# A change to a kernel

A Trainium2 kernel in Tile. Each change is traced through the code before it is run; then its result is given, and at the end why.

## The inputs

From the reference program:

~~~python
D_MODEL = 1024
BATCH = 1
SEQ = 512
DEPTH = 2
N_MIXERS = 2
N_SSD_LAYERS = (DEPTH + 1) // 2
N_HGRN_LAYERS = DEPTH // 2
SSD_EXPAND = 2
SSD_D_INNER = SSD_EXPAND * D_MODEL
SSD_HEAD_DIM = 64
SSD_N_HEADS = SSD_D_INNER // SSD_HEAD_DIM
SSD_N_GROUPS = 4
SSD_HEADS_PER_GROUP = SSD_N_HEADS // SSD_N_GROUPS
SSD_D_STATE = 128
SSD_CONV_WIDTH = 4
SSD_CHUNK = 128
SSD_BC_DIM = SSD_N_GROUPS * SSD_D_STATE
SSD_CONV_DIM = SSD_D_INNER + 2 * SSD_BC_DIM
SSD_IN_DIM = SSD_D_INNER + SSD_CONV_DIM + SSD_N_HEADS
HGRN_EXPAND = 128
HGRN_N_HEADS = D_MODEL // HGRN_EXPAND
HGRN_HEAD_V = D_MODEL // HGRN_N_HEADS
HGRN_CHUNK = 64
HGRN_IN_DIM = 4 * D_MODEL
D_FF = 4 * D_MODEL
PLE_DIM = 256
DEEPNORM_ALPHA = (2.0 * DEPTH) ** 0.25
DEEPNORM_BETA = (8.0 * DEPTH) ** -0.25
LN_EPS = 1e-5
RMS_EPS = 1e-5
kernel_name = "hybrid_ssd_hgrn2_deepnorm_trunk"
~~~

The reference program's inputs, by name, type and shape:

~~~text
x: float32 [1, 512, 1024]
p: float32 [2, 1, 512, 256]
ssd_w_in: float32 [1, 1024, 5152]
ssd_conv_w: float32 [1, 4, 3072]
ssd_conv_b: float32 [1, 3072]
ssd_dt_bias: float32 [1, 32]
ssd_a_log: float32 [1, 32]
ssd_d: float32 [1, 32]
ssd_norm_w: float32 [1, 2048]
ssd_w_out: float32 [1, 2048, 1024]
hgrn_w_in: float32 [1, 1024, 4096]
hgrn_lower_bounds: float32 [1, 1024]
hgrn_norm_w: float32 [1, 128]
hgrn_w_out: float32 [1, 1024, 1024]
ln_g: float32 [2, 2, 1024]
ln_b: float32 [2, 2, 1024]
mlp_w1: float32 [2, 1024, 4096]
mlp_w2: float32 [2, 4096, 1024]
ple_w_proj: float32 [2, 256, 1024]
ple_w_gate: float32 [2, 1024, 1024]
~~~

## The kernel

This version passes the check below. Parts that the changes do not touch are left out, as marked.

~~~python
from contextlib import ExitStack
import numpy as np
import concourse.bass as bass
from concourse import mybir
from concourse._compat import with_exitstack
F32 = mybir.dt.float32
F32R = mybir.dt.float32r
U8 = mybir.dt.uint8
AF = mybir.ActivationFunctionType
ALU = mybir.AluOpType
PSUM = bass.MemoryType.PSUM
P = 128
T = 512
NCH = 4
D = 1024
DI = 2048
NG = 4
FF = 4096
PLE = 256
ALPHA = 4.0 ** 0.25
EPS = 1e-5
LEAD = 100
RAWS = 3
FIRST = 1000
SOON = 40
TURN = 200
PERIODS = ("TTTTTTTT",) + 3 * ("TTQTQTQTQTQTQTQ",) + ("QQQQQQQ",)
SUMS = (150, 300, 300, 300)
JOBS = "q0 q1 v0 q2 q3 g0 q4 q5 v1 q6 q7 g1 o".split()
LEADIN = 6.0
GAPS = (6.0, 12.0, 9.0, 9.0), (11.0, 10.0, 10.0, 10.0), (12.0, 11.0, 11.0, 11.0), (10.0, 9.0, 5.0, 4.0), (4.0, 4.0, 5.0, 0.0)
CONSTS = dict(ident=P, triu=P, eps=1, convw=96, convb=24, dskip=16, snw=16, dtc=2, hlb=8, hnw=1)
@with_exitstack
def trunk(ctx: ExitStack, tc, a):
    nc = tc.nc
    pool = lambda name, bufs, **kw: ctx.enter_context(tc.tile_pool(name=name, bufs=bufs, **kw))
    cpool = pool("consts", 1)
    raws = pool("raws", RAWS)
    whip = pool("whip", 6)
    wlop = pool("wlop", 6)
    b8 = pool("b8", 9)
    accp = pool("accp", 1)
    w4 = pool("w4", 2)
    sm = pool("sm", 2)
    pad = pool("pad", 1)
    psj = pool("psj", 4, space=PSUM)
    pst = pool("pst", 1, space=PSUM)
    psy = pool("psy", 1, space=PSUM)
    psm = pool("psm", 1, space=PSUM)
    uid = [0]
    def nm(s):
        uid[0] += 1
        return f"{s}_{uid[0]}"
    def mk(p, shape, tag, dt=F32, **kw):
        return p.tile(list(shape), dt, tag=tag, name=nm(tag), **kw)
    def f32(t):
        return t.bitcast(F32)
    two = dict(cv=2, cm=2, cbm=2, pv=2)
    mlp = dict(r=8, blk=2, sg=2)
    bufs = dict(ssd=dict(two, xs=3, sz=3, btok=2, xdt=2, xw=2, ecs=2, ss=2), mlp0=mlp, hgrn=dict(qx=2, f=2, k=4, qo=2, qt=4, xc=2, gg=2, tot=4, sc=2, scd=2, btok=2), mlp1=mlp)
    phase = []
    def begin(name):
        if phase:
            phase[1].__exit__(None, None, None)
            phase.clear()
        phase.append(tc.tile_pool(name=name, bufs=1, reuse_waits="tile"))
        phase.append(phase[0].__enter__())
        phase.reverse()
        phase.append(bufs[name])
    def tmp(tag, shape, dt=F32):
        return mk(phase[0], shape, tag, dt, bufs=phase[2].get(tag, 1))
    def bank(p, tag):
        return mk(p, [P, T], tag)
    def bc(ap, axis, n):
        v = ap.unsqueeze(axis)
        shape = list(v.shape)
        shape[axis] = n
        return v.to_broadcast(shape)
    def unit(src, lead=LEAD):
        n = src.shape[1]
        with tc.high_priority(offset=lead):
            raw = mk(raws, [P, 1024], "raw")
            nc.sync.dma_start(raw[:, :n], src)
        return split(raw[:, :n], lead)
    def split(f, lead=LEAD):
        n = f.shape[1]
        with tc.high_priority(offset=lead):
            hi = mk(whip, [P, 1024], "whi", F32R)
            nc.scalar.copy(hi[:, :n], f)
            lo = mk(wlop, [P, 1024], "wlo", F32R)
            nc.vector.tensor_sub(lo[:, :n], f, f32(hi[:, :n]))
        return hi, lo
    def mm3(out, sh, sl, mh, ml, start, stop, **kw):
        nc.tensor.matmul(out, sh, mh, start=start, stop=False, **kw)
        nc.tensor.matmul(out, sh, ml, start=False, stop=False, **kw)
        nc.tensor.matmul(out, sl, mh, start=False, stop=stop, **kw)
    class Split:
        def __init__(self, n):
            self.hi = [mk(b8, [P, 4, T], "b8", F32R) for _ in range((n + 3) // 4)]
            self.lo = [mk(b8, [P, 4, T], "b8", F32R) for _ in range((n + 3) // 4)]
        def h(self, k, sl=slice(0, T)):
            return self.hi[k // 4][:, k % 4, sl]
        def l(self, k, sl=slice(0, T)):
            return self.lo[k // 4][:, k % 4, sl]
    def project(src, xs, ps, m=P, tok=slice(0, T)):
        hi, lo = src
        for k in range(8):
            c = slice(k * m, (k + 1) * m)
            mm3(ps[:m, tok], hi[:, c], lo[:, c], xs.h(k, tok), xs.l(k, tok), k == 0, k == 7)
    nc.gpsimd.memset(mk(pad, [P, 16], "pad"), 0.0)
    begin("ssd")
    acc = mk(accp, [P, NCH, D], "acc")
    zero = tmp("y", [P, P])
    with tc.high_priority(offset=FIRST + 100):
        nc.vector.memset(zero, 0.0)
        rest = bank(psm, "pm")
        for i in range(8):
            nc.tensor.matmul(rest[:, 0:P], zero, zero, start=True, stop=True)
    x_s = Split(8)
    early = [(mk(whip, [P, 4, 256], "whi", F32R), mk(wlop, [P, 4, 256], "wlo", F32R)) for _ in range(2)]
    with tc.high_priority(offset=FIRST):
        slots = [acc[:, k, 0:768] for k in range(4)]
        slots += [mk(w4, [P, 2, T], "ab"[k % 2]).rearrange("p a t -> p (a t)")[:, 0:768] for k in range(4)]
        for k in range(8):
            nc.sync.dma_start(slots[k], a["xw"][k])
            if k == 3:
                dtw = mk(raws, [P, 1024], "raw")
# ... lines 128 to 141 left out
    for name, n in CONSTS.items():
        cols[name] = cst[:, at : at + n]
        at += n
    ident, triu, eps = cols["ident"], cols["triu"], cols["eps"]
    convw = cols["convw"].rearrange("p (i k) -> p i k", k=4)
    convb, dskip, snw, hlb, hnw = (cols[n] for n in ("convb", "dskip", "snw", "hlb", "hnw"))
    dtc = cols["dtc"]
    ones_l = tmp("cm", [P, P])
    nc.gpsimd.memset(ones_l, 1.0)
    ones_s = mk(cpool, [P, 64], "ones_s")
    nc.gpsimd.memset(ones_s, 1.0 / 512)
    def ln_params(i):
        g = mk(w4, [P, D], "a")
        b = mk(w4, [P, D], "b")
        nc.sync.dma_start(g, a["ln"][2 * i : 2 * i + 1, :].to_broadcast([P, D]))
        nc.sync.dma_start(b, a["ln"][2 * i + 1 : 2 * i + 2, :].to_broadcast([P, D]))
        return g, b
    def layer_norm(c, gb, sums, junk):
        src = acc[:, c, :]
        mv = mk(sm, [P, 2], "lnmv")
        sd = mk(sm, [P, 1], "lnsd")
        if sums is None:
            st = mk(sm, [P, 2, 6], "lnst")
            for h in range(2):
                nc.vector.bn_stats(st[:, h, :], src[:, h * 512 : (h + 1) * 512])
            nc.vector.bn_aggr(mv, st.rearrange("p a b -> p (a b)"))
            nc.scalar.activation(sd, mv[:, 1:2], AF.Sqrt, bias=eps)
        else:
            nc.vector.tensor_scalar(mv[:, 0:1], sums[:, c, 0:1], sums[:, c, 1:2], -1.0 / D, ALU.add, ALU.mult)
            sq = mk(sm, [P, 2], "lnsq")
            for h in range(2):
                nc.scalar.activation(
# ... lines 174 to 176 left out
            nc.scalar.activation(sd, mv[:, 1:2], AF.Sqrt, scale=1.0 / D, bias=eps)
        rs = mk(sm, [P, 1], "lnrs")
        nc.vector.reciprocal(rs, sd)
        shift = ALU.subtract if sums is None else ALU.add
        nc.vector.scalar_tensor_tensor(src, src, mv[:, 0:1], gb[0], shift, ALU.mult)
        nc.vector.scalar_tensor_tensor(src, src, rs, gb[1], ALU.mult, ALU.add)
    def transpose_split(src, dst, c):
        sl = slice(c * P, (c + 1) * P)
        pts = bank(pst, "pt"), bank(psm, "pm")
        for q, pt in enumerate(pts):
            for j in range(4):
                k = 4 * q + j
                nc.tensor.transpose(pt[:, j * P : (j + 1) * P], src[:, k * P : (k + 1) * P], ident)
        for q, pt in enumerate(pts):
            v = pt.rearrange("p (j t) -> p j t", j=4)
            h = dst.hi[q][:, :, sl]
            with tc.high_priority(offset=TURN):
                nc.scalar.copy(h, v)
                nc.vector.tensor_sub(dst.lo[q][:, :, sl], v, f32(h))
    def out_part(units, n, xs, c, h, first, scale, last=False, sums=None):
        sl = slice(c * P, (c + 1) * P)
        ps = bank(psj, "pj")
        for k in range(n):
            hi, lo = units[k // 2]
            ks = slice((k % 2) * 512, (k % 2 + 1) * 512)
            mm3(ps, xs.h(k, sl), xs.l(k, sl), hi[:, ks], lo[:, ks], k == 0, k == n - 1)
        d = acc[:, c, h * 512 : (h + 1) * 512]
        with tc.high_priority(offset=SOON if last else 0):
            if scale is not None:
                nc.vector.scalar_tensor_tensor(d, ps, scale[:, c : c + 1], d, ALU.mult, ALU.add)
            elif sums is not None:
                nc.vector.tensor_tensor_reduce(d, ps, d, 1.0, 0.0, ALU.add, ALU.add, sums[:, c, h : h + 1])
            elif first:
                nc.vector.scalar_tensor_tensor(d, d, ALPHA, ps, ALU.mult, ALU.add)
            else:
                nc.vector.tensor_add(d, ps, d)
    def out_project(w, xs, first, after=None, turned=None, sums=None, scale=None):
        if after is not None:
            units = [unit(w[i]) for i in range(4)]
            for c in range(NCH):
                for h in range(2):
                    out_part(units[2 * h : 2 * h + 2], 4, xs, c, h, first, scale, True, sums)
                after(c)
                turned(c)
        else:
            for h in range(2):
                units = [unit(w[2 * h + i]) for i in range(2)]
                for c in range(NCH):
                    out_part(units, 4, xs, c, h, first, scale)
    def norm(i, junk=lambda: tmp("sg", [P, T])):
        gb = ln_params(i)
        h_s = Split(8)
        sums = mk(sm, [P, NCH, 2], "lnsum") if i else None
        def chunk(c):
            with tc.high_priority(offset=SOON if c < 2 or i % 2 == 0 else 0):
                layer_norm(c, gb, sums, junk)
        return h_s, chunk, lambda c: transpose_split(acc[:, c, :], h_s, c), sums
# ... lines 234 to 236 left out
        def put(name, f):
            hi, lo = blk[name][:, 0, ks, :], blk[name][:, 1, ks, :]
            nc.scalar.copy(hi, f)
            nc.vector.tensor_sub(lo, f, f32(hi))
# ... lines 241 to 251 left out
    def weight_sums(w, lead):
        t = [[None, None] for _ in range(4)]
        def load(i, u, src):
            t[i][u] = tmp("r", [P, 1024])
            nc.sync.dma_start(t[i][u], src)
# ... lines 257 to 267 left out
        return t
    def block_product(w, blk, lead, first, after=None, turns=None, sums=None):
        t1, t2, t3, t4 = weight_sums(w, lead)
        seen = set() if first else {(i, j) for i in range(2) for j in range(2)}
        banks = {}
        def product(x, f, name, start, i, j, turns=None):
            us = [split(v) if f in (t1, t2, t3, t4) else unit(v) for v in f]
            if start:
# ... lines 276 to 297 left out
            seen.add((i, j))
        p1 = lambda: product("a11", w[0][0], "x", True, 0, 0)
        p2 = lambda: product("a12", w[1][0], "z", True, 0, 0)
        p6 = lambda: product("s2", t2, "x", False, 1, 0)
        p7 = lambda: product("s3", t3, "y", True, 1, 1)
        p5 = lambda: product("s1", t1, "x", False, 1, 1)
        p4 = lambda: product("a22", t4, "y", False, 1, 0)
        p3 = lambda: product("s4", w[1][1], "x", False, 0, 1, turns)
        for f in (p1, p7, p6, p4, p5, p2, p3) if after else (p1, p2, p6, p7, p5, p4, p3):
            f()
            if after and f is p5:
                after(0), after(1)
            if after and f is p3:
                after(2), after(3)
            yield
    def mlp_and_gate(layer, h_s, last):
        w1, w2 = a[f"w1_{layer}"], a[f"w2_{layer}"]
        blocks = {}
        def hidden(g):
# ... lines 317 to 321 left out
            for p in range(2):
                tiles = [4 * (2 * g + r) + 2 * p + i for r in range(2) for i in range(2)]
                us = []
                if g == p == 0:
                    for m in tiles:
                        us.append((unit(w1[m]), bank(psj, "pj")))
                        project(us[-1][0], h_s, us[-1][1], tok=slice(0, 256))
                zs = []
                for r in range(2):
                    z = mk(w4, [P, 2, T], "ab"[r])
                    for i in range(2):
# ... lines 333 to 335 left out
                        else:
                            ps = bank(psj, "pj")
                            project(unit(w1[tiles[2 * r + i]]), h_s, ps)
                        nc.scalar.activation(z[:, i], ps, AF.Relu)
                        if i == 1:
                            nc.scalar.activation(z, z, AF.Square)
                            zs.append(z)
                            if r == 1:
                                half_blocks(blocks[g], *zs, p)
                        yield
        for g, period in enumerate(PERIODS):
            if g < 4:
                tiles = hidden(g)
            if g > 0:
# ... lines 350 to 357 left out
                w = [[[w2[8 * g - 8 + 4 * i + 2 * j + u] for u in range(2)] for j in range(2)] for i in range(2)]
                products = block_product(w, blocks.pop(g - 1), SUMS[g - 1], g == 1, *((after, lambda: turned(0), sums) if g == 4 else ()))
            for op in period:
                next(tiles if op == "T" else products)
        x_n = None if last else Split(8)
        late = []
        def turn(h, c):
            sl = slice(c * P, (c + 1) * P)
            pt = bank(pst, "pt")
            for j in range(4):
                nc.tensor.transpose(pt[:, j * P : (j + 1) * P], acc[:, c, h * 512 + j * P : h * 512 + (j + 1) * P], ident)
            v = pt.rearrange("p (j t) -> p j t", j=4)
            hh = x_n.hi[h][:, :, sl]
            nc.scalar.copy(hh, v)
            nc.vector.tensor_sub(x_n.lo[h][:, :, sl], v, f32(hh))
        pps = {}
        def proj(c, pu):
            pp = pps[c] = bank(*((psj, "pj") if c > 1 and pps else (psy, "py%d" % (c % 2))))
            for k in range(2):
                ks = slice(k * 512, (k + 1) * 512)
                mm3(pp, p_s[0][:, k, c * P : (c + 1) * P], p_s[1][:, k, c * P : (c + 1) * P], pu[0][:, ks], pu[1][:, ks], k == 0, k == 1)
        for h in range(2):
            pu = unit(a[f"wp_{layer}"][h])
            gu = [unit(a[f"wg_{layer}"][4 * h + j]) for j in range(4)]
            for c in range(NCH):
# ... lines 383 to 388 left out
                if h == 1:
                    proj(c, pu)
                pp = pps.pop(c)
                pg = bank(psj, "pj")
                sg = tmp("sg", [P, T])
                parts = 2 if last and h == 1 and c == NCH - 1 else 1
                for i in range(parts):
                    n = 512 // parts
                    if i:
                        pg = bank(psj, "pj")
                    cs = slice(i * n, (i + 1) * n)
                    for k in range(8):
                        ks = slice((k % 2) * 512 + i * n, (k % 2) * 512 + (i + 1) * n)
                        mh, ml = gu[k // 2][0][:, ks], gu[k // 2][1][:, ks]
                        mm3(pg[:, cs], h_s.h(k, sl), h_s.l(k, sl), mh, ml, k == 0, k == 7)
                        if h == 0 and c < 2 and k == 2:
                            turned(c + 2)
                    nc.scalar.activation(sg[:, cs], pg[:, cs], AF.Sigmoid)
# ... lines 407 to 409 left out
                    nc.vector.tensor_add(d, sg[:, cs], d)
                    if last:
                        nc.sync.dma_start(a["out"][c * P : (c + 1) * P, fs], d)
                while late:
                    late.pop(0)()
                if not last:
                    late.append(lambda h=h, c=c: turn(h, c))
        return x_n, late
    ps = bank(psj, "pj")
    first = [bank(psy, "py0"), bank(psy, "py1")]
    for k in range(8):
        if k == 6:
            for i in range(8):
                for c in range(NCH):
                    nc.tensor.matmul(
                        ps[32 * c : 32 * c + 32, 0:P],
                        dtw[:, 32 * i : 32 * i + 32],
                        slots[i][:, c * P : (c + 1) * P],
                        start=i == 0,
                        stop=i == 7,
                        skip_group_check=True,
                    )
        parts = [tuple(v[:, k % 4, i * P : (i + 1) * P] for v in early[k // 4]) for i in range(2)]
        if k == 0:
            for out, (hi, lo) in zip(first, parts):
                nc.tensor.matmul(out, hi, x_s.h(0), start=True, stop=False)
            for out, (hi, lo) in zip(first, parts):
                nc.tensor.matmul(out, lo, x_s.h(0), start=False, stop=False)
            for out, (hi, lo) in zip(first, parts):
                nc.tensor.matmul(out, hi, x_s.l(0), start=False, stop=False)
        else:
            for out, (hi, lo) in zip(first, parts):
                mm3(out, hi, lo, x_s.h(k), x_s.l(k), False, k == 7)
    row = lambda tag: tmp(tag, [P, P])
    dtb, alog = dtc[:, 0:1], dtc[:, 1:2]
    pre = ps[:, 0:P]
    ab = row("xs")
    nc.scalar.activation(ab, pre, AF.Abs, bias=dtb)
    nc.scalar.activation(ab, ab, AF.Exp, scale=-1.0)
    vb = row("sz")
    nc.vector.tensor_scalar(vb, pre, dtb, 0.0, ALU.add, ALU.max)
    up = row("cv")
    nc.vector.tensor_scalar_add(up, ab, 1.0)
    r1 = row("cbm")
    nc.vector.scalar_tensor_tensor(r1, up, -1.0, ab, ALU.add, ALU.subtract)
    ru = row("cbm")
    nc.vector.reciprocal(ru, up)
    nc.vector.tensor_mul(r1, r1, ru)
    nc.scalar.activation(up, up, AF.Ln)
    nc.vector.tensor_sub(up, up, r1)
    dt = row("xdt")
    nc.vector.tensor_add(dt, vb, up)
    ea = mk(cpool, [P, 1], "ea")
    nc.scalar.activation(ea, alog, AF.Exp)
    da = row("xs")
    nc.vector.tensor_scalar(da, dt, ea, -1.0, ALU.mult, ALU.mult)
    cs = row("y")
    nc.vector.tensor_tensor_scan(cs, ones_l, da, 0.0, ALU.mult, ALU.add)
    csd = a["csd"]
    for c in range(NCH):
        nc.sync.dma_start(csd[:, c * P : (c + 1) * P], cs[32 * c : 32 * c + 32, :])
    wt = row("sz")
    nc.scalar.activation(wt, cs, AF.Exp, scale=-1.0, bias=cs[:, P - 1 : P])
    nc.vector.tensor_mul(wt, wt, dt)
    def dt_tail():
        pt = bank(psm, "pm")
        for i, src in enumerate((dt, wt, cs)):
            nc.tensor.transpose(pt[:, i * P : (i + 1) * P], src, ident)
        t = mk(cpool, [P, 3, NCH, 32], "toks")
        nc.vector.tensor_copy(t, pt[:, : 3 * P].rearrange("p (i c h) -> p i c h", i=3, c=NCH))
        return [t[:, i] for i in range(3)]
    def conv_silu(ps, i, out):
        cv = tmp("cv", [P, T])
        nc.scalar.activation(cv, ps, AF.Identity, scale=convw[:, i, 3:4], bias=convb[:, i : i + 1])
        for k in range(3):
            d = 3 - k
            nc.vector.scalar_tensor_tensor(cv[:, d:], ps[:, : T - d], convw[:, i, k : k + 1], cv[:, d:], ALU.mult, ALU.add)
        nc.scalar.activation(out, cv, AF.Silu)
    wssd = a["wssd"]
    def projected(i):
        if i < 2:
            return first[i]
        ps = bank(psj, "pj")
        project(unit(wssd[i - 2]), x_s, ps)
        return ps
    def bc_group(g):
        bcm = []
        for which in range(2):
            ps = projected(10 * g + which)
            t = tmp(("bm", "cm")[which], [P, T])
            conv_silu(ps, 16 + 4 * which + g, t)
            bcm.append(t)
        return bcm
    def bc_prep(bcm, pt, spare):
        bm, cm = bcm
        for c in range(3):
            nc.tensor.transpose(pt[:, c * P : (c + 1) * P], bm[:, c * P : (c + 1) * P], ident)
        btok = tmp("btok", [P, 3, P])
        nc.scalar.copy(btok, pt[:, : 3 * P].rearrange("p (c n) -> p c n", c=3))
        pc = bank(psy, spare)
        for c in range(NCH):
            sl = slice(c * P, (c + 1) * P)
            nc.tensor.matmul(pc[:, sl], bm[:, sl], cm[:, sl], start=True, stop=True)
        cbm = tmp("cbm", [P, T])
        nc.vector.tensor_mul(
            cbm.rearrange("p (c l) -> p c l", c=NCH), pc.rearrange("p (c l) -> p c l", c=NCH), bc(triu, 1, NCH)
        )
        return btok, cbm, cm
    toks = []
    prep, live, decay = {}, {}, {}
    def x_part(j):
        ps = projected(10 * (j // 4) + 2 + 2 * (j % 4))
        xs = tmp("xs", [P, T])
        conv_silu(ps, j, xs)
        live[j] = [xs]
    def z_part(j):
        ps = projected(10 * (j // 4) + 3 + 2 * (j % 4))
        sz = tmp("sz", [P, T])
        nc.scalar.activation(sz, ps, AF.Silu)
        live[j].append(sz)
    def load_decay(j):
        csb = mk(w4, [P, 2, T], "a")
        nc.sync.dma_start(csb, bass.AP(tensor=csd.tensor, offset=csd.offset + 2 * j * T, ap=[[0, P], [T, 2], [1, T]]))
        decay[j] = csb
    def turn_x(j, pt):
        dt_tok, w_tok, cs_tok = toks
        xs = live[j][0]
        for c in range(NCH):
            nc.tensor.transpose(pt[:, c * P : (c + 1) * P], xs[:, c * P : (c + 1) * P], ident)
        hs = slice(2 * j, 2 * j + 2)
        ptv = pt.rearrange("p (c h q) -> p c h q", c=NCH, h=2)
        xw = tmp("xw", [P, 3, 2, 64])
        nc.vector.tensor_mul(xw, ptv[:, 0:3], bc(w_tok[:, 0:3, hs], 3, 64))
        xdt = tmp("xdt", [P, NCH, 2, 64])
        nc.vector.tensor_mul(xdt, ptv, bc(dt_tok[:, :, hs], 3, 64))
        live[j] += [xw, xdt]
    def decays(j):
        dt_tok, w_tok, cs_tok = toks
        csb = decay.pop(j)
        btok, cbm, cm = prep[j // 4]
        cd = mk(sm, [P, 2, NCH], "cd")
        nc.scalar.activation(cd, csb.rearrange("p h (c l) -> p h c l", c=NCH)[:, :, :, P - 1], AF.Exp)
        m = mk(w4, [P, 2, T], "b")
        for r in range(2):
            for c in range(NCH):
                sl = slice(c * P, (c + 1) * P)
                nc.vector.tensor_scalar(
                    m[:, r, sl], csb[:, r, sl], cs_tok[:, c, 2 * j + r : 2 * j + r + 1], 0.0, ALU.subtract, ALU.min
                )
        ecs = tmp("ecs", [P, 2, 3 * P])
        nc.scalar.activation(ecs, csb[:, :, P:], AF.Exp)
        nc.scalar.activation(m, m, AF.Exp)
        nc.vector.tensor_mul(m, m, bc(cbm, 1, 2))
        nc.vector.tensor_mul(ecs, ecs, bc(cm[:, P:], 1, 2))
        live[j] += [cd, m, ecs]
    def states(j):
        xs, sz, xw, xdt, cd, m, ecs = live[j]
        btok = prep[j // 4][0]
        pst_ = bank(psm, "pm")
        for c in range(3):
            nc.tensor.matmul(
                pst_[:, c * P : (c + 1) * P], btok[:, c, :], xw[:, c].rearrange("p h q -> p (h q)"), start=True, stop=True
            )
        pv = tmp("pv", [P, 3, 2, 64])
        stv = pst_[:, : 3 * P].rearrange("p (c h q) -> p c h q", c=3, h=2)
        with tc.high_priority(offset=LEAD + SOON):
            nc.vector.tensor_copy(pv[:, 0], stv[:, 0])
            for c in range(1, 3):
                nc.vector.tensor_mul(pv[:, c], pv[:, c - 1], bc(cd[:, :, c], 2, 64))
                nc.vector.tensor_add(pv[:, c], stv[:, c], pv[:, c])
        live[j].append(pv)
    def mixed(j):
        xs, sz, xw, xdt, cd, m, ecs, pv = live.pop(j)
        yd = bank(psy, "py%d" % (j % 2))
        for c in range(NCH):
            sl = slice(c * P, (c + 1) * P)
            for r in range(2):
                nc.tensor.matmul(yd[64 * r : 64 * r + 64, sl], xdt[:, c, r, :], m[:, r, sl], start=True, stop=c == 0)
            for r in range(2 if c else 0):
                nc.tensor.matmul(
                    yd[64 * r : 64 * r + 64, sl],
                    pv[:, c - 1, r, :],
                    ecs[:, r, (c - 1) * P : c * P],
                    start=False,
                    stop=True,
                )
        return yd, xs, sz
    ys, ss = {}, {}
    def finish(j, yd, xs, sz):
        g, i = j // 4, j % 4
        if i == 0:
            ys[g] = Split(4)
        y = tmp("y", [P, T])
        nc.vector.scalar_tensor_tensor(y, xs, dskip[:, j : j + 1], yd, ALU.mult, ALU.add)
        nc.vector.tensor_mul(y, y, sz)
        w = snw[:, j : j + 1]
        nc.scalar.activation(ys[g].h(i), y, AF.Copy, scale=w)
        nc.vector.scalar_tensor_tensor(ys[g].l(i), y, w, f32(ys[g].h(i)), ALU.mult, ALU.subtract)
        sq = tmp("ss" if i == 0 else "sq", [P, T])
        nc.scalar.activation(sq, y, AF.Square)
        if i == 0:
            ss[g] = sq
        else:
            nc.vector.tensor_add(ss[g], ss[g], sq)
    def rms_group(g, pr):
        for c in range(NCH):
            for r in range(0, P, 64):
                nc.tensor.matmul(
                    pr[r : r + 64, 64 * c : 64 * c + 64], ss[g][:, c * P + r : c * P + r + 64], ones_s, start=True, stop=True
                )
        ri = mk(sm, [P, NCH], "ri")
        nc.scalar.activation(ri, pr[:, : 64 * NCH].rearrange("p (c n) -> p c n", c=NCH)[:, :, 0], AF.Sqrt, bias=eps)
        nc.vector.reciprocal(ri, ri)
        return ri
    def pieces(g, ri):
        for h in range(2):
            units = [unit(a["wso"][4 * g + 2 * h + i]) for i in range(2)]
            for c in range(NCH):
                out_part(units, 4, ys[g], c, h, False, ri)
                yield
    outs = iter(())
    bcm = {}
    with tc.manual_schedule(engines={mybir.EngineType.PE}):
        for j in range(17):
            if j < 16:
                load_decay(j)
                if j % 4 == 0:
                    bcm[j // 4] = bc_group(j // 4)
                x_part(j)
            if j == 0:
                z_part(0)
                continue
            if j == 4:
                nc.sync.dma_start(acc, a["x"])
                for c in range(NCH):
                    nc.vector.tensor_scalar(acc[:, c, :], acc[:, c, :], ALPHA, None, ALU.mult)
            if j == 1:
                z_part(1)
                prep[0] = bc_prep(bcm[0], bank(pst, "pt"), "py0")
                toks.extend(dt_tail())
                turn_x(0, bank(psy, "py1"))
                decays(0)
                continue
            if j == 2:
                turn_x(1, bank(pst, "pt"))
                decays(1)
                states(0)
                z_part(2)
                states(1)
                finish(0, *mixed(0))
                turn_x(2, bank(pst, "pt"))
                decays(2)
                continue
            if j == 16:
                next(outs), next(outs)
            states(j - 1)
            done = mixed(j - 2)
            if j % 4 == 2 and j > 2:
                outs = pieces(j // 4 - 1, rms_group(j // 4 - 1, bank(psy, "py1")))
            finish(j - 2, *done)
            if j < 16:
                z_part(j)
                if j % 4 == 0:
                    prep[j // 4] = bc_prep(bcm[j // 4], bank(psm, "pm"), "py1")
                turn_x(j, bank(pst, "pt"))
                decays(j)
                next(outs, None), next(outs, None)
        next(outs)
        finish(15, *mixed(15))
        next(outs)
        for _ in outs:
            pass
    h_s, *after = norm(0)
    out_project(a["wso"][12:16], ys[3], False, *after, scale=rms_group(3, bank(psm, "pm")))
    begin("mlp0")
    x_s, late = mlp_and_gate(0, h_s, False)
    begin("hgrn")
    maskf = tmp("mf", [P, 32])
    nc.sync.dma_start(maskf, a["masks"][:, 0:32])
    masks = tmp("mu", [P, 112], U8)
    raw_masks = tmp("tot", [P, 256])
    nc.sync.dma_start(raw_masks[:, 0:112], a["masks"][:, 32:])
    nc.vector.tensor_copy(masks, raw_masks[:, 0:112])
    full = [tmp("sc", [P, NCH, P]) for _ in range(2)]
    for t in full:
        nc.gpsimd.memset(t, 0.0)
    lb0 = mk(cpool, [P, 8], "lb0")
    nc.vector.tensor_sub(lb0, hlb, hlb)
    nc.scalar.activation(lb0, lb0, AF.Exp)
    lbr = mk(cpool, [P, 8], "lbr")
    nc.vector.reciprocal(lbr, lb0)
    nc.vector.tensor_mul(lb0, lb0, lbr)
    lb = mk(cpool, [P, 8], "lb")
    nc.vector.tensor_sub(lb, lb0, lb0)
    lbc = mk(cpool, [P, 8], "lbc")
    nc.vector.tensor_scalar(lbc, lb, -1.0, 1.0, ALU.mult, ALU.add)
    def gated(i, which, by_chunk=False):
        name = "vg"[which]
        pair = [mk(w4, [P, NCH, 256], "ab"[which]) for _ in range(2 - i)]
        if i:
            if which == 0:
                made["last"] = mk(b8, [P, 2, NCH, 256], "b8")
            pair.append(made["last"][:, which])
        ps = {}
        def part(c, j, un):
            if j == 0:
                ps[c] = bank(psj, "pj")
            sl = slice(c * P, (c + 1) * P)
            for k in range(2):
                hi, lo = (v[:, k * 512 : (k + 1) * 512] for v in un)
                mm3(ps[c], x_s.h(2 * j + k, sl), x_s.l(2 * j + k, sl), hi, lo, j == k == 0, j == 3 and k == 1)
                yield 0.68
            if j == 3:
                for t, half in zip(pair, (0, 256)):
                    nc.scalar.activation(t[:, c, :], ps[c][:, half : half + 256], AF.Silu if which else AF.Copy)
        source = lambda j: unit(a["whvg"][8 * i + 4 * which + j])
# ... lines 726 to 730 left out
        else:
            for j in range(4):
                un = source(j)
                for c in range(NCH):
                    yield from part(c, j, un)
        made[name, 2 * i], made[name, 2 * i + 1] = pair
    def qf(h):
        ps = []
        for w in range(2):
            hi, lo = unit(a["whq"][2 * h + w])
            ps.append(bank(psj, "pj"))
            for k in range(8):
                c = slice(k * P, (k + 1) * P)
                mm3(ps[w], hi[:, c], lo[:, c], x_s.h(k), x_s.l(k), k == 0, k == 7)
                yield 0.68
            if w == 0:
                q = tmp("qx", [P, 32, 40])
                nc.scalar.copy(
                    q[:, :, 0:16].rearrange("p n (r j) -> p n r j", r=4), ps[0].rearrange("p (n j r) -> p n r j", n=32, r=4)
# ... lines 750 to 754 left out
        nc.scalar.activation(kk, ps[1], AF.Sigmoid, scale=-1.0)
        nc.scalar.activation(kk, kk, AF.Copy, scale=lbc[:, h : h + 1])
        made["q", h] = q, f, kk
    def out0():
        for h in range(2):
            units = [unit(a["who"][2 * h + i]) for i in range(2)]
            for c in range(NCH):
                sl = slice(c * P, (c + 1) * P)
                ps = bank(psj, "pj")
                for k in range(4):
                    hi, lo = units[k // 2]
# ... lines 766 to 770 left out
    def background():
        values = gated(0, 0, True)
        for _ in range(8):
            yield next(values)
        for f in late:
            f()
        for job in JOBS:
            i = int(job[1:] or 0)
            if job == "v0":
                yield from values
                continue
            yield from out0() if job == "o" else qf(i) if job[0] == "q" else gated(i, "vg".index(job[0]))
    made = {}
    bg = background()
    credit = [0.0]
    def need(*key):
        while key not in made:
            next(bg)
        return made[key]
    def fill(n):
        credit[0] += n
        while credit[0] > 0:
            n = next(bg, None)
            if n is None:
                return
            credit[0] -= n
    vec = nc.vector
    R = range(2)
    def scores(n):
        q, f, kk = zip(*(need("q", 2 * n + r) for r in R))
        own = lambda: [bank(psy, "py%d" % r) for r in R]
        groups = lambda t: t.rearrange("p (n j r) -> p n r j", n=32, r=4)
        rj = lambda t, r: t.rearrange("p n (r j) -> p n r j", r=r)
        fg = [groups(t) for t in f]
        small = [tmp("scd", [P, NCH, 32]) for r in R]
        for r in R:
            vec.tensor_mul(rj(q[r][:, :, 16:28], 3), rj(q[r][:, :, 4:16], 3), fg[r][:, :, 1:4, :])
# ... lines 808 to 810 left out
        def blocks(ps, base, n, moving):
            for r in R:
                for c in range(NCH):
                    for b in range(4):
                        ts = slice(128 * c + 32 * b, 128 * c + 32 * b + 32)
                        nc.tensor.matmul(
                            ps[r][32 * b : 32 * b + 32, base + n * c : base + n * c + n],
                            kk[r][:, ts],
                            moving(r, 4 * c + b),
                            start=True,
                            stop=True,
                        )
        def choose(view, at, psv):
            n = view.shape[3]
            m = masks[:, at : at + 8 * n].rearrange("p (g a b) -> p g a b", g=2, a=n)
            vec.copy_predicated(view, bc(m, 1, NCH), psv)
        pc = own()
        blocks(pc, 0, 80, lambda r, b: q[r][:, 2 * b : 2 * b + 2, :].rearrange("p n x -> p (n x)"))
        q4 = [tmp("qo", [P, 32, 28]) for r in R]
        tots = [tmp("tot", [P, 256]) for r in R]
        t4 = [t[:, 0:128] for t in tots]
        fr = [t.rearrange("p (n r) -> p n r", r=4) for t in f]
        for r in R:
            out = q4[r][:, :, 0:16].rearrange("p n (j r) -> p n r j", r=4)
            f0 = fg[r][:, :, 0, :]
            for i, (at, step) in enumerate(((0, 16), (28, 8))):
                for e in range(2):
                    vec.tensor_mul(out[:, :, 2 * i + e, :], q[r][:, :, at + step * e : at + step * e + 4], f0)
# ... lines 839 to 859 left out
        pc = own()
        blocks(pc, 0, 56, lambda r, b: q4[r][:, 2 * b : 2 * b + 2, :].rearrange("p n x -> p (n x)"))
        qt = [tmp("qt", [P, T]) for r in R]
# ... lines 863 to 888 left out
        xc = [tmp("xc", [P, NCH, 3, 32]) for r in R]
# ... lines 890 to 904 left out
        pc = [t.rearrange("p (c l) -> p c l", c=NCH) for t in own()]
# ... lines 906 to 918 left out
        tot = []
# ... lines 920 to 940 left out
        kk, qt, tot, small = made["tail", n]
        s = halves[n // 2]
        spare = lambda: [bank(pst, "pt"), bank(psm, "pm")]
        pt = spare()
# ... lines 945 to 993 left out
        pt = spare()
# ... lines 995 to 1019 left out
        for _ in bg:
# ... lines 1021 to 1041 left out
def _tiles_m(w):
    k, m = w.shape
    return np.ascontiguousarray(w.reshape(k // P, P, m // P, P).transpose(2, 1, 0, 3)).reshape(m // P, P, k)
def _tiles_g(w):
    k = w.shape[0]
    v = w.reshape(k // 512, 2, 2, P, 2, 512).transpose(0, 4, 1, 3, 2, 5)
    return np.ascontiguousarray(v).reshape(k // 128, P, D)
def _tiles_h(w):
    k = w.shape[0]
    v = w.reshape(k // 256, 2, P, 2, 512).transpose(3, 0, 2, 1, 4)
    return np.ascontiguousarray(v).reshape(k // 128, P, D)
def _cols(v):
    return np.ascontiguousarray(v.reshape(-1, P).T)
def _rows(v):
    return np.ascontiguousarray(v.reshape(-1, P, v.shape[1]).transpose(1, 0, 2))
def kernel(**inputs):
# ... lines 1058 to 1076 left out
    dtc = np.tile(np.stack([g["ssd_dt_bias"][0], g["ssd_a_log"][0]], axis=1), (4, 1))
# ... lines 1078 to 1111 left out
    for name, v in arrays.items():
        v = np.ascontiguousarray(v)
        feeds[f"in_{name}"] = v
        args[name] = nc.dram_tensor(f"in_{name}", v.shape, mybir.dt.from_np(v.dtype), kind="ExternalInput").ap()
    args["csd"] = nc.dram_tensor("csd", (32, T), F32).ap()
    args["out"] = nc.dram_tensor("out_0", (T, D), F32, kind="ExternalOutput").ap()
# ... lines 1118 to 1122 left out
~~~

## The check

Each version is built for the chip and then run in the instruction-level simulator with its race detector on. The run must end, and the outputs must be finite and agree with the reference within bounds. A version can fail by a data race, a semaphore race, a deadlock, NaN or inf, wrong values, a read of memory that it has not written, or a refusal by the build. The simulator fills memory that was never written with NaN and refuses most reads of bytes that still belong to an earlier tile. Tile gives a tile its slot at its first write; tiles of one tag take their slots in the order in which the code first writes them, while other ready work may be reordered; a deadlock over slots is found when the kernel is built. The race detector takes semaphore waits and drains, with what follows from them, as order. Queue order serves between TensorE's matmuls and transposes, except in the row-tile case below; on another engine it does not order a compute instruction's write after an earlier compute instruction's read, whatever the distance. It also counts as data races, when nothing orders them, two engines on one PSUM bank and 32-partition quadrant, reads included; two matmuls from different row tiles of one tiling mode into one bank and quadrant; and two Pool instructions in which different Q7 cores both read or both write the same 16 partitions, the cores being counted from each operand's start partition. A wait on an engine's compute instruction covers its earlier compute instructions. Most reads of SBUF or PSUM bytes last written under another tensor's name are refused, padding included.

## Change 1, to the kernel above

~~~diff
--- before.py
+++ after.py
@@ -55,9 +55,9 @@
         return p.tile(list(shape), dt, tag=tag, name=nm(tag), **kw)
     def f32(t):
         return t.bitcast(F32)
-    two = dict(cv=2, cm=2, cbm=2, pv=2)
+    two = dict(cv=2, cm=2)
     mlp = dict(r=8, blk=2, sg=2)
-    bufs = dict(ssd=dict(two, xs=3, sz=3, btok=2, xdt=2, xw=2, ecs=2, ss=2), mlp0=mlp, hgrn=dict(qx=2, f=2, k=4, qo=2, qt=4, xc=2, gg=2, tot=4, sc=2, scd=2, btok=2), mlp1=mlp)
+    bufs = dict(ssd=dict(two, xs=4, sz=4, xdt=2, ecs=2, ss=2), mlp0=mlp, hgrn=dict(qx=2, f=2, k=4, qo=2, qt=4, xc=2, gg=2, tot=4, sc=2, scd=2, btok=2), mlp1=mlp)
     phase = []
     def begin(name):
         if phase:
@@ -452,7 +452,7 @@
     nc.vector.tensor_scalar_add(up, ab, 1.0)
     r1 = row("cbm")
     nc.vector.scalar_tensor_tensor(r1, up, -1.0, ab, ALU.add, ALU.subtract)
-    ru = row("cbm")
+    ru = row("btok")
     nc.vector.reciprocal(ru, up)
     nc.vector.tensor_mul(r1, r1, ru)
     nc.scalar.activation(up, up, AF.Ln)
@@ -500,13 +500,12 @@
             conv_silu(ps, 16 + 4 * which + g, t)
             bcm.append(t)
         return bcm
-    def bc_prep(bcm, pt, spare):
+    def bc_prep(bcm, pt, pc):
         bm, cm = bcm
         for c in range(3):
             nc.tensor.transpose(pt[:, c * P : (c + 1) * P], bm[:, c * P : (c + 1) * P], ident)
         btok = tmp("btok", [P, 3, P])
         nc.scalar.copy(btok, pt[:, : 3 * P].rearrange("p (c n) -> p c n", c=3))
-        pc = bank(psy, spare)
         for c in range(NCH):
             sl = slice(c * P, (c + 1) * P)
             nc.tensor.matmul(pc[:, sl], bm[:, sl], cm[:, sl], start=True, stop=True)
@@ -516,7 +515,7 @@
         )
         return btok, cbm, cm
     toks = []
-    prep, live, decay = {}, {}, {}
+    prep, live, decay, pair = {}, {}, {}, {}
     def x_part(j):
         ps = projected(10 * (j // 4) + 2 + 2 * (j % 4))
         xs = tmp("xs", [P, T])
@@ -526,29 +525,39 @@
         ps = projected(10 * (j // 4) + 3 + 2 * (j % 4))
         sz = tmp("sz", [P, T])
         nc.scalar.activation(sz, ps, AF.Silu)
-        live[j].append(sz)
+        if j in live:
+            live[j].insert(1, sz)
+        return sz
     def load_decay(j):
         csb = mk(w4, [P, 2, T], "a")
         nc.sync.dma_start(csb, bass.AP(tensor=csd.tensor, offset=csd.offset + 2 * j * T, ap=[[0, P], [T, 2], [1, T]]))
         decay[j] = csb
-    def turn_x(j, pt):
+    def turn_pair(k, pts):
         dt_tok, w_tok, cs_tok = toks
-        xs = live[j][0]
-        for c in range(NCH):
-            nc.tensor.transpose(pt[:, c * P : (c + 1) * P], xs[:, c * P : (c + 1) * P], ident)
-        hs = slice(2 * j, 2 * j + 2)
-        ptv = pt.rearrange("p (c h q) -> p c h q", c=NCH, h=2)
-        xw = tmp("xw", [P, 3, 2, 64])
-        nc.vector.tensor_mul(xw, ptv[:, 0:3], bc(w_tok[:, 0:3, hs], 3, 64))
-        xdt = tmp("xdt", [P, NCH, 2, 64])
-        nc.vector.tensor_mul(xdt, ptv, bc(dt_tok[:, :, hs], 3, 64))
-        live[j] += [xw, xdt]
+        xw = tmp("xw", [P, 3, 2, 2, 64])
+        pair[k] = [xw, mk(sm, [P, 2, 2, NCH], "cd")]
+        for t, pt in enumerate(pts):
+            xs = live[2 * k + t][0]
+            for c in range(NCH):
+                nc.tensor.transpose(pt[:, c * P : (c + 1) * P], xs[:, c * P : (c + 1) * P], ident)
+        views = [pt.rearrange("p (c h q) -> p c h q", c=NCH, h=2) for pt in pts]
+        for t, v in enumerate(views):
+            j = 2 * k + t
+            nc.vector.tensor_mul(xw[:, :, t], v[:, 0:3], bc(w_tok[:, 0:3, 2 * j : 2 * j + 2], 3, 64))
+        for t, v in enumerate(views):
+            j = 2 * k + t
+            xdt = tmp("xdt", [P, NCH, 2, 64])
+            nc.vector.tensor_mul(xdt, v, bc(dt_tok[:, :, 2 * j : 2 * j + 2], 3, 64))
+            live[j].append(xdt)
     def decays(j):
         dt_tok, w_tok, cs_tok = toks
+        if j % 2 == 0:
+            cd = pair[j // 2][1]
+            for t in range(2):
+                last = decay[j + t].rearrange("p h (c l) -> p h c l", c=NCH)[:, :, :, P - 1]
+                nc.scalar.activation(cd[:, t], last, AF.Exp)
         csb = decay.pop(j)
         btok, cbm, cm = prep[j // 4]
-        cd = mk(sm, [P, 2, NCH], "cd")
-        nc.scalar.activation(cd, csb.rearrange("p h (c l) -> p h c l", c=NCH)[:, :, :, P - 1], AF.Exp)
         m = mk(w4, [P, 2, T], "b")
         for r in range(2):
             for c in range(NCH):
@@ -561,25 +570,25 @@
         nc.scalar.activation(m, m, AF.Exp)
         nc.vector.tensor_mul(m, m, bc(cbm, 1, 2))
         nc.vector.tensor_mul(ecs, ecs, bc(cm[:, P:], 1, 2))
-        live[j] += [cd, m, ecs]
-    def states(j):
-        xs, sz, xw, xdt, cd, m, ecs = live[j]
-        btok = prep[j // 4][0]
-        pst_ = bank(psm, "pm")
+        live[j] += [m, ecs]
+    def states(k):
+        xw, cd = pair[k]
+        btok = prep[k // 2][0]
+        ps = bank(pst, "pt"), bank(psm, "pm")
+        st = [ps[c // 2][:, c % 2 * 256 : c % 2 * 256 + 256] for c in range(3)]
         for c in range(3):
-            nc.tensor.matmul(
-                pst_[:, c * P : (c + 1) * P], btok[:, c, :], xw[:, c].rearrange("p h q -> p (h q)"), start=True, stop=True
-            )
-        pv = tmp("pv", [P, 3, 2, 64])
-        stv = pst_[:, : 3 * P].rearrange("p (c h q) -> p c h q", c=3, h=2)
+            nc.tensor.matmul(st[c], btok[:, c, :], xw[:, c].rearrange("p t h q -> p (t h q)"), start=True, stop=True)
+        pv = tmp("pv", [P, 3, 2, 2, 64])
+        st = [v.rearrange("p (t h q) -> p t h q", t=2, h=2) for v in st]
         with tc.high_priority(offset=LEAD + SOON):
-            nc.vector.tensor_copy(pv[:, 0], stv[:, 0])
+            nc.vector.tensor_copy(pv[:, 0], st[0])
             for c in range(1, 3):
-                nc.vector.tensor_mul(pv[:, c], pv[:, c - 1], bc(cd[:, :, c], 2, 64))
-                nc.vector.tensor_add(pv[:, c], stv[:, c], pv[:, c])
-        live[j].append(pv)
+                nc.vector.tensor_mul(pv[:, c], pv[:, c - 1], bc(cd[:, :, :, c], 3, 64))
+                nc.vector.tensor_add(pv[:, c], st[c], pv[:, c])
+        pair[k].append(pv)
     def mixed(j):
-        xs, sz, xw, xdt, cd, m, ecs, pv = live.pop(j)
+        xs, sz, xdt, m, ecs = live.pop(j)
+        pv = pair[j // 2][2][:, :, j % 2]
         yd = bank(psy, "py%d" % (j % 2))
         for c in range(NCH):
             sl = slice(c * P, (c + 1) * P)
@@ -613,10 +622,7 @@
             nc.vector.tensor_add(ss[g], ss[g], sq)
     def rms_group(g, pr):
         for c in range(NCH):
-            for r in range(0, P, 64):
-                nc.tensor.matmul(
-                    pr[r : r + 64, 64 * c : 64 * c + 64], ss[g][:, c * P + r : c * P + r + 64], ones_s, start=True, stop=True
-                )
+            nc.tensor.matmul(pr[:, 64 * c : 64 * c + 64], ss[g][:, c * P : (c + 1) * P], ones_s, start=True, stop=True)
         ri = mk(sm, [P, NCH], "ri")
         nc.scalar.activation(ri, pr[:, : 64 * NCH].rearrange("p (c n) -> p c n", c=NCH)[:, :, 0], AF.Sqrt, bias=eps)
         nc.vector.reciprocal(ri, ri)
@@ -629,56 +635,65 @@
                 yield
     outs = iter(())
     bcm = {}
+    def some(n):
+        for _ in range(n):
+            next(outs)
+    PIECES = {3: (2, 2), 4: (2, 2), 5: (2, 2), 6: (2, 2)}
     with tc.manual_schedule(engines={mybir.EngineType.PE}):
-        for j in range(17):
-            if j < 16:
+        bcm[0] = bc_group(0)
+        for j in range(2):
+            load_decay(j)
+            x_part(j)
+            z_part(j)
+        prep[0] = bc_prep(bcm[0], bank(pst, "pt"), bank(psy, "py0"))
+        toks.extend(dt_tail())
+        turn_pair(0, (bank(psy, "py1"), bank(psj, "pj")))
+        for k in range(1, 9):
+            i, j = 2 * k, 2 * k + 1
+            mine, theirs = PIECES.get(k, (0, 0))
+            decays(i - 2)
+            if k < 8:
+                if k in (4, 6):
+                    bcm[k // 2] = bc_group(k // 2)
+                x_part(i)
+            else:
+                finish(13, *held[:2], z_part(13))
+                z_part(14)
+            states(k - 1)
+            if k in (3, 5, 7):
+                outs = pieces(k // 2 - 1, rms_group(k // 2 - 1, bank(psj, "pj")))
+            decays(i - 1)
+            some(mine)
+            if k < 8:
+                load_decay(i)
+                x_part(j)
                 load_decay(j)
-                if j % 4 == 0:
-                    bcm[j // 4] = bc_group(j // 4)
-                x_part(j)
-            if j == 0:
-                z_part(0)
-                continue
-            if j == 4:
+            some(theirs)
+            if k == 1:
+                bcm[1] = bc_group(1)
+            elif k < 7:
+                z_part(i - 2)
+                z_part(i - 1)
+            elif k == 7:
+                z_part(12)
+            else:
+                z_part(15)
+                some(4)
+            if k == 2:
                 nc.sync.dma_start(acc, a["x"])
                 for c in range(NCH):
                     nc.vector.tensor_scalar(acc[:, c, :], acc[:, c, :], ALPHA, None, ALU.mult)
-            if j == 1:
-                z_part(1)
-                prep[0] = bc_prep(bcm[0], bank(pst, "pt"), "py0")
-                toks.extend(dt_tail())
-                turn_x(0, bank(psy, "py1"))
-                decays(0)
-                continue
-            if j == 2:
-                turn_x(1, bank(pst, "pt"))
-                decays(1)
-                states(0)
-                z_part(2)
-                states(1)
-                finish(0, *mixed(0))
-                turn_x(2, bank(pst, "pt"))
-                decays(2)
-                continue
-            if j == 16:
-                next(outs), next(outs)
-            states(j - 1)
-            done = mixed(j - 2)
-            if j % 4 == 2 and j > 2:
-                outs = pieces(j // 4 - 1, rms_group(j // 4 - 1, bank(psy, "py1")))
-            finish(j - 2, *done)
-            if j < 16:
-                z_part(j)
-                if j % 4 == 0:
-                    prep[j // 4] = bc_prep(bcm[j // 4], bank(psm, "pm"), "py1")
-                turn_x(j, bank(pst, "pt"))
-                decays(j)
-                next(outs, None), next(outs, None)
-        next(outs)
-        finish(15, *mixed(15))
-        next(outs)
-        for _ in outs:
-            pass
+            done = [mixed(i - 2), (mixed(i - 1))] if k != 7 else [mixed(12)]
+            if k == 7:
+                live[13].insert(1, None)
+                held = mixed(13)
+            if k < 8:
+                if k % 2 == 0:
+                    prep[k // 2] = bc_prep(bcm[k // 2], bank(psj, "pj"), bank(psj, "pj"))
+                turn_pair(k, (bank(pst, "pt"), bank(psm, "pm")))
+            for t, d in enumerate(done):
+                finish(i - 2 + t, *d)
+        some(4)
     h_s, *after = norm(0)
     out_project(a["wso"][12:16], ys[3], False, *after, scale=rms_group(3, bank(psm, "pm")))
     begin("mlp0")
~~~

### Trace

1. The hunks in diff order.
- `two`/`bufs`: cbm, pv, btok and xw drop from 2 slots to 1; xs and sz rise from 3 to 4.
- `ru` moves from tag cbm to btok.
- `bc_prep` takes a ready bank `pc` in place of a psy tag name.
- `pair` is added. `z_part` inserts at index 1 and returns sz.
- `turn_pair` replaces `turn_x`: xw is [P,3,2,2,64] and cd is [P,2,2,NCH], each covering two j.
- `decays` fills cd for both members at even j. `live` loses xw, cd and pv.
- `states(k)` handles a pair in banks pt and pm with 256 columns per chunk. `mixed` slices pv.
- `rms_group` uses one 128-column matmul per chunk.
- The main loop is rewritten for k=1..8 with `some`, `PIECES` and `held`; psj gains new users.

2. List layout in `live[j]`. For j=0: `x_part` gives [xs], `z_part` inserts sz, `turn_pair(0)` appends xdt, and `decays(0)` adds m, ecs. `mixed` unpacks `xs, sz, xdt, m, ecs`, which matches. For j=2, z comes late: [xs,xdt,m,ecs] at k=2, then `insert(1, sz)` gives the same order. For j=13, `live[13].insert(1, None)` at k=7 precedes `held = mixed(13)`; at k=8, 13 is no longer in `live`, so `z_part(13)` only returns sz, and `finish(13, *held[:2], z_part(13))` receives yd, xs, sz. For j=14 and 15, z is inserted at k=8 before `done` is formed. The z indices run 0,1 / 2..11 over k=2..6 / 12 / 13,14,15, so every one occurs once.

3. Is `pair[k]` right at each use? `turn_pair` makes [xw, cd], `states` unpacks two and appends pv, and `mixed` reads index 2. At k=1: `decays(0)` writes cd[:,0] and cd[:,1] from decay[0] and decay[1], both loaded in the prologue, and `states(0)` follows. At k=8, `decays(14)` reads decay[15], loaded at k=7. `decay.pop(j)` removes only j, so j+1 survives. Both halves of cd are therefore written before `cd[:, :, :, c]` is read.

4. Shapes. `xw[:, :, t]` is [P,3,2,64], against v[:,0:3] of the same shape and w_tok [P,3,2] broadcast on axis 3. `xw[:, c]` flattens to 256 contiguous floats. st[0] and st[1] are columns 0:256 and 256:512 of pt; st[2] is 0:256 of pm, so each output stays in one 2 KiB bank. `cd[:, :, :, c]` is [P,2,2], broadcast to [P,2,2,64], matching pv[:, c]. Each VectorE add has one PSUM input, within the Trainium skill's limit of at most one. Two start matmuls share bank pt, but neither accumulates, and the skill states that a first matmul clears bits over the bank, not data. Values hold.

5. `rms_group`: stationary ss[:, c*P:(c+1)*P], 128 columns, gives token t of chunk c on partition t. The old pair of 64-column matmuls placed r..r+63 on the same partitions. ones_s is [P,64], so the 64 columns agree, and column 0 is read. No difference.

6. Slots, taken in code order. PE is fixed to code order and tiles of a tag are first written in code order, so a slot deadlock needs a release that comes later in the code than the write needing it.
- xs, 4 slots: ab, da, xs0, xs1; xs2 and xs3 take ab and da, both dead after the dt chain. xs4 at k=2 needs xs0, whose last read is `finish(0)` at the end of k=1. At k=7, xs12..xs15 fill four; xs13 is held into k=8 and no xs follows.
- sz, 4: vb, wt, sz0, sz1; sz2 at k=2 takes vb, and sz3 takes wt, last read in `dt_tail`. sz4 at k=3 takes sz0, done at k=1.
- xdt, 2: dt, xdt0, then xdt1 after `dt_tail` has transposed dt. xdt2 and xdt3 come in `turn_pair(1)`, after `mixed(0)` and `mixed(1)`.
- ecs and m, 2 each: `decays(2)` at k=2 follows `mixed(0)`; `decays(14)` follows `mixed(12)` at k=7.
- csb (tag a), 2: `load_decay(2)` at k=1 follows `decays(1)`.

7. The tags cut to one slot.
- xw: `turn_pair(1)` at the end of k=1 follows `states(0)` in k=1.
- pv: `states(1)` at k=2 follows `mixed(0)` and `mixed(1)`; `states(7)` at k=8 follows `mixed(13)` at k=7.
- cbm: r1 dies at `tensor_sub(up, up, r1)`. cbm of group 1 is written at the end of k=2, after `decays(3)` in that trip; group 2 at k=4 after `decays(7)`.
- btok: ru dies at `tensor_mul(r1, r1, ru)`. Group 1 follows `states(1)` in k=2, and group 2 follows `states(3)` in k=4. `prep[k // 2]` in `states(k)` matches.
- bm has one slot: group 1 is written at k=1 after `bc_prep` of group 0; group 2 at k=4 after the prep at k=2.
- cm has two: ones_l, cm0; cm1 takes ones_l's slot after the scan; cm2 at k=4 takes cm0's, last read by `decays(3)`; cm3 at k=6 takes cm1's, last read by `decays(7)`.

8. PSUM. pt and pm alternate between `states(k-1)` and `turn_pair(k)`, each read before the next use in code. In the prologue `bc_prep` uses pt and py0, `dt_tail` pm, and `turn_pair(0)` py1 and a psj bank; `first` held py0 and py1 until the convolutions of `bc_group(0)`. `mixed(13)` holds py1 from k=7; `finish(13)` reads it at k=8 before `mixed(15)` takes py1. psj's new users (rms, prep, turn) are each read right after being written, so four banks never all wait on later PE work. Tile supplies the engine waits on these tiles, whole banks each.

9. Output pieces. `pieces` yields 8 times. Group 0: made at k=3, 4 taken there and 4 at k=4. Group 1: k=5 and k=6. Group 2: made at k=7, none taken, 4 at k=8 and 4 after the loop. `next(outs)` never exhausts. ys[0] is complete after `finish(3)` at k=2, ys[1] after k=4, and ys[2] after k=6. acc is loaded and scaled at k=2, before the first piece. Units: two held plus one for a projection, within 6.

10. b8 has 9 slots: x_s 4, ys0 2, ys1 2. ys2 at the end of k=5 takes the ninth and one of ys0's, last read at k=4. ys3 at k=7 follows ys1's last read at k=6. Feasible.

11. Space. The printed ssd tags go from 53 KiB to 53.5: cbm -2, pv 0, btok -1.5, xw 0, xs +2, sz +2. cd adds 64 bytes. Whole: consts about 3648 bytes, raws 12288, whip and wlop 49152, b8 73728, acc 16384, w4 16384, sm 768, pad 64, ssd 54784, in all 227200. That exceeds the skill's usual 208 KiB, as does the passing version at 226624, so the scratch must be set in unseen lines. Against 229376 bytes 2176 remain. The hgrn pool alone prints 50432 bytes without gg and btok, whose shapes lie in left-out lines, so that phase may well set the peak. The growth is 576 bytes; the exact limit is not visible.

12. Weighing. No wrong index, early read or slot cycle was found. The riskiest new access is the py1 bank held across the trip boundary, closed by `finish(13, *held[:2], z_part(13))` standing before `mixed(15)`. The next is single-slot pv, closed by both `mixed` calls preceding the next `states`. What remains is the small space growth and the unseen limit. The forecast is that the version will pass.

Verdict before the run: it passes the check (chance of passing: 85 in 100).

### Result

The version passed the check. It also gave the right result on a Trainium2 chip.

## Why change 1 passed

A near version read memory that it had not written, or went out of bounds:

~~~text
RuntimeError: Attempt to read data for sbuf tensor cd_71_467 (id: 63) accessed memory that's partially uninitialized
~~~

From that version to this one:

~~~diff
--- before.py
+++ after.py
@@ -552,8 +552,11 @@
     def decays(j):
         dt_tok, w_tok, cs_tok = toks
+        if j % 2 == 0:
+            cd = pair[j // 2][1]
+            for t in range(2):
+                last = decay[j + t].rearrange("p h (c l) -> p h c l", c=NCH)[:, :, :, P - 1]
+                nc.scalar.activation(cd[:, t], last, AF.Exp)
         csb = decay.pop(j)
         btok, cbm, cm = prep[j // 4]
-        cd = pair[j // 2][1][:, j % 2]
-        nc.scalar.activation(cd, csb.rearrange("p h (c l) -> p h c l", c=NCH)[:, :, :, P - 1], AF.Exp)
         m = mk(w4, [P, 2, T], "b")
         for r in range(2):
~~~

The weakest place is `states(k - 1)`, which stands between `decays(i - 2)` and `decays(i - 1)`. It multiplies by `bc(cd[:, :, :, c], 3, 64)`, so it reads both members of the pair before the odd member's `decays` is issued.

This version keeps that right with `if j % 2 == 0:` and `for t in range(2):`. The even call writes `cd[:, 0]` and `cd[:, 1]` from `decay[j]` and `decay[j + 1]`. Both rows were loaded one trip earlier (in the prologue for j=0), and `decay.pop(j)` removes only j.

The near version wrote `pair[j // 2][1][:, j % 2]` once per call. At k=1 only `cd[:, 0]` existed when `states(0)` read the tile, and `cd[:, 1]` was written later in code, by `decays(1)`. The message names a cd tile as partially uninitialized, which fits exactly. Tile's dependencies follow the traced order, so it does not make the read wait for a write traced after it.

The deciding rule, that most reads of never-written bytes are refused, this one included, comes from the check and the message. The old kernel was safe because each `decays(j)` made its own cd and `states(j)` followed it. The chip result for this version is given; none is given for the near version.

The trace in hindsight. Step 3 decided it: it showed both cd halves written at even j, with decay[j+1] already loaded, before `states` reads them. 

Step 12 ranked the held py1 bank and single-slot pv above cd, although cd is where the near version broke; step 3 had already closed it.

The result settles step 11's doubt: 576 bytes of growth (512 in ssd tags, 64 in cd) fit. That step rested on left-out lines for the limit and for part of the hgrn pool. The slot order in steps 6, 7 and 10 also held, since the build found no deadlock.

To carry over. When per-item tiles are merged into one tile for a pair, check that every member's part is written in code before the first read that spans the pair, and that each writer's own source is loaded by then.
